# A change to a kernel

A Trainium2 kernel in raw Bass. Each change is traced through the code before it is run; then its result is given, and at the end why.

## The inputs

From the reference program:

~~~python
D_MODEL = 2048
BATCH = 1
SEQ = 256
DEPTH = 1
CTX_LEN = 256
GRID_W = 64
HEAD_DIM = 128
ATT_W = (3 * D_MODEL) // 4
N_Q_HEADS = ATT_W // HEAD_DIM
N_KV_HEADS = 4
Q_PER_KV = N_Q_HEADS // N_KV_HEADS
KV_W = N_KV_HEADS * HEAD_DIM
FNET_W = D_MODEL // 4
N_FNET_GROUPS = 4
FNET_GROUP = FNET_W // N_FNET_GROUPS
ROPE_THETA = 10000.0
ROPE_AXIS_DIM = HEAD_DIM // 2
ROPE_NFREQ = ROPE_AXIS_DIM // 2
Q_BLOCK = 128
EPS = 1e-6
OFF_Q = 0
OFF_K = OFF_Q + ATT_W
OFF_V = OFF_K + KV_W
OFF_ZA = OFF_V + KV_W
OFF_UB = OFF_ZA + ATT_W
OFF_ZB = OFF_UB + FNET_W
OFF_GA = OFF_ZB + FNET_W
OFF_GB = OFF_GA + D_MODEL
IN_W = OFF_GB + D_MODEL
R_ZA = 0
R_UB = OFF_UB - OFF_ZA
R_ZB = OFF_ZB - OFF_ZA
R_GA = OFF_GA - OFF_ZA
R_GB = OFF_GB - OFF_ZA
SB_HEADS = 16
SB_HEAD_DIM = 128
SB_BLOCK = 128
GDN_HEADS = 16
GDN_K_DIM = 128
GDN_V_DIM = 128
GDN_CONV = 4
GDN_CHUNK = 64
D_FF = -(-8 * D_MODEL // (3 * 256)) * 256
D_SB = SB_HEADS * SB_HEAD_DIM
D_GDN_K = GDN_HEADS * GDN_K_DIM
def setup_inputs(seed=0):
    out = dict(first_inputs(seed))
    for name, value in second_inputs(seed + 1).items():
        if name != "x":
            out[name + "_2"] = value
    return out
def setup_inputs(seed=0):
    import zlib
    import numpy as np
    out = dict(_drawn_inputs(seed))
    spreads = {}
    factors = {'ctx': 3.473,
     'b_ada': 8.0,
     'norm_g': 8.0,
     'q_norm_g': 8.0,
     'k_norm_g': 8.0,
     'final_g': 5.395,
     'b_mod_2': 2.756,
     'norm1_w_2': 8.0,
     'q_norm_w_2': 26.307,
     'k_norm_w_2': 28.749,
     'o_norm_w_2': 8.0,
     'norm2_w_2': 8.0}
    for name, (base, spread) in spreads.items():
        noise = np.random.default_rng([zlib.crc32(name.encode()), seed]).standard_normal(out[name].shape)
        drawn = base * np.exp(spread * noise) if base else spread * noise
        out[name] = __import__('jax').numpy.asarray(drawn.astype(out[name].dtype))
    for name, factor in factors.items():
        out[name] = (out[name] * factor).astype(out[name].dtype)
    return out
~~~

## The kernel

This version passes the check below. Parts that the changes do not touch are left out, as marked.

~~~python
from contextlib import ExitStack
import numpy as np
import concourse.bass as bass
from concourse import mybir
F32 = mybir.dt.float32
F32R = mybir.dt.float32r
ALU = mybir.AluOpType
ACT = mybir.ActivationFunctionType
AX = mybir.AxisListType
P = 128
D = 2048
T = 256
M = T // P
KT = D // P
W = 512
G4 = W // P
CK = 2
EPS = 1e-6
# ... lines 19 to 31 left out
RAW = 6
# ... lines 33 to 39 left out
ADA_VE = 4
# ... lines 41 to 44 left out
    def __init__(self, phase, o, chunks, src, buf, k0, kind, dst=None):
        self.phase, self.o, self.chunks, self.src, self.buf, self.k0 = phase, o, chunks, src, buf, k0
        self.kind, self.dst = kind, dst
class Track:
    def __init__(self, eng, items):
        self.eng, self.items, self.steps, self.due = eng, list(items), None, None
# ... lines 51 to 64 left out
class Chain:
    def __init__(self, eng, sem):
        self.eng, self.sem, self.n = eng, sem, 0
    def __call__(self, ins):
        self.n += 1
        ins.then_inc(self.sem, 1)
        self.eng.wait_ge(self.sem, self.n)
def plan(stripes):
    n = f = mg = res = 0
    evs, stores = [], [0, 0]
    for idx, st in enumerate(stripes):
        st.idx, st.bank, st.n0 = idx, 2 * (idx % 2), n
        n += st.chunks
        st.end = n
        st.f, st.mg = f, mg
        if st.kind in ("store", "rows"):
            st.ev, st.slot = len(evs), len(evs) % 2
            st.prev = evs[st.ev - 2] if st.ev >= 2 else None
            evs.append(st)
# ... lines 84 to 89 stand in the diff
        f += st.kind in ("up", "mb", "mp")
        mg += st.kind in ("mb", "mp")
    return n
def program(nc, a, y_out, dram):
    ctx = ExitStack()
    with ctx:
        def sb(name, shape, dt=F32):
            return ctx.enter_context(nc.sbuf_tensor(name, shape, dt))
        sems = {}
        class Sems:
            def __getitem__(self, name):
                if name not in sems:
                    sems[name] = ctx.enter_context(nc.semaphore(name))
                return sems[name]
        s = Sems()
        ps = ctx.enter_context(nc.psum_tensor("ps", [P, 8, 512], F32))
# ... lines 106 to 110 left out
        c.ident, c.upper, c.strict, c.levels = (consts[k] for k in ("ident", "upper", "strict", "levels"))
        c.mask, c.dft_d, c.dft_n, c.rope = (consts[k] for k in ("mask", "dft_d", "dft_n", "rope"))
        c.c_cols, c.b_ada, c.b_vec = (consts[k] for k in ("c_cols", "b_ada", "b_vec"))
        c.g1, c.g2, c.g3, c.q_g, c.k_g = (consts[k] for k in ("g1", "g2", "g3", "q_g", "k_g"))
# ... lines 115 to 117 left out
        sc_tmp = sb("sc_tmp", [P, 3, KT])
        mod1 = sb("mod1", [P, 4 * ADA_TE, 2])
        modv = sb("modv", [P, 4 * (ADA_VE + 24)])
        A = sb("A", [P, 4, KT])
        stat = sb("stat", [P, 8])
        neghalf = sb("neghalf", [P, 32])
        qgs = sb("qgs", [P, HD])
# ... lines 125 to 131 stand in the diff
        hT = [sb("hT_hi", [P, KT, T], F32R), sb("hT_lo", [P, KT, T], F32R)]
        ost = sb("ost", [P, 2, M, W])
# ... lines 134 to 139 stand in the diff
            E = one.enter_context(nc.sbuf_tensor("E", [P, 4, D], F32))
        ff_sig, ff_row, mg_tmp = E[:, 0, 0:M * W], E[:, 1, 0:M * W], E[:, 1, M * W:]
        mg_gate = [E[:, 2 + h].rearrange("p (k m n) -> p k m n", k=2, m=M) for h in range(2)]
        ARENA = 48 * 256 + 4 * D
        arena = sb("arena", [P, ARENA])
        braw = arena[:, KT * T:KT * T + KT * 2 * NH2].rearrange("p (t n) -> p t n", t=KT)
        def carver(at=0):
# ... lines 147 to 156 left out
                                   **{k: d for k, d in zip(names[1:], dims[1:])})
            return take
        def bank(b, n=512):
# ... lines 160 to 166 stand in the diff
        def cols_of(t, col):
            return t.rearrange("(m p) n -> p m n", p=P)[:, :, col:col + W]
        SC = KT // CK
        S = []
        at_chunk = {}
        def stripe(phase, chunks, src, buf, k0, kind, dst=None):
            o = sum(st.phase == phase for st in S)
# ... lines 174 to 177 left out
            stripe("ctx", SC, tile_of(a["w_kv"], k * W), fT, 0, "store", cols_of(dram.pc, k * W))
# ... lines 179 to 184 left out
            st = stripe("out1", SC, tile_of(a["w_out"], k * W), hT, 0, "rows")
# ... lines 186 to 207 left out
            st = stripe("dnb", 2 * FB, tile_of(a["w_down_2"], k * W, FA * W), fT, 0, "rows")
# ... lines 209 to 211 left out
        B = at_chunk["in2"]
        RING0 = ADA_TE * SC
        MC = SC
        def turns_of(phase):
            return [st for st in S if st.phase == phase and st.kind in ("gate", "ma", "mp")]
        def wait(eng, sem, value):
            if value > 0:
                eng.wait_ge(sem, value)
# ... lines 220 to 228 stand in the diff
                eng.wait_ge(s["ff_ev"], 2 * st.f + 1 + (st.kind == "up"))
        MODS = [(tile_of(w_ada, 2 * D + j * W), 0) for j in range(ADA_VE)] + [(tile_of(w_mod, j * W), 2) for j in range(24)]
        FFB = at_chunk["ffa"]
        mod_from = [(0, 2), (14, 2), (28, 2), (42, 3), (62, 3), (82, 3), (102, 3), (122, 3), (146, 2), (162, 2), (178, 2),
                    (194, 2)]
        mod_from += [(B + at, 2) for at in (2, 18, 54, 95, 136, 177, 204, 222, 240, 258, 276, 294)]
        mod_from += [(FFB + at, 2) for at in (4, 24, 44, 64)]
        mod_at, sum_at = {}, {}
        for j, (base, step) in enumerate(mod_from):
            base = max(base, max(sum_at, default=-1) + 1)
# ... lines 239 to 245 left out
        def load_chunk(sp, n):
            slot = (RING0 + n) % RAW
# ... lines 248 to 252 left out
            st, kc = of_chunk[n]
            sp.dma_start(raw[:, slot], st.src(kc)).then_inc(s[f"raw{slot}"], 16)
        def load_mod(sp, beat):
            if beat in mod_at:
                j, mk = mod_at[beat]
                wait(sp, s["mod_ve"], j * KT + (mk - 1) * CK)
# ... lines 259 to 266 stand in the diff
                sp.dma_start(mp(y_out[0])[:, :, st.o * W:(st.o + 1) * W], E[:, 0:2, st.o * W:(st.o + 1) * W]).then_inc(
                    s["out_st"], 16)
        def stream_sp(sp, items):
# ... lines 270 to 282 left out
        def split_hi(act, n):
            use, slot = divmod(RING0 + n, RAW)
            act.wait_ge(s[f"raw{slot}"], 16 * (use + 1))
            wait(act, s["pe"], n - HL + 1)
            nc.scalar.copy(w_hi[:, n % HL], raw[:, slot]).then_inc(s["hi"], 1)
        def split_lo(dve, n):
            slot = (RING0 + n) % RAW
            dve.wait_ge(s["hi"], n + 1)
# ... lines 291 to 303 stand in the diff
            if st.o == 0:
                dve.wait_ge(s["gr_act"], 4 * ((st.res - 1) // 4 + 1))
# ... lines 306 to 317 stand in the diff
                split_hi(act, n)
            for beat in range(CHUNKS):
                if beat + HL < CHUNKS:
# ... lines 321 to 328 stand in the diff
                    side.run(beat)
                if beat + 1 in hooks:
                    hooks[beat + 1](act)
        def stream_dve(dve, items, hooks):
# ... lines 333 to 335 left out
            for beat in range(CHUNKS):
                if beat in mod_at:
                    mod_dve(dve, *mod_at[beat])
                if beat + HL < CHUNKS:
# ... lines 340 to 349 stand in the diff
                        merge_dve(dve, st)
                for side in sides:
                    side.run(beat)
                if beat in sum_at:
                    j = sum_at[beat]
                    dve.wait_ge(s["mod_sum"], j + 1)
                    nc.vector.tensor_tensor(modv[:, j * G4:(j + 1) * G4], bank(S[of_chunk[beat][0].idx - 1].bank, G4),
                                            c.b_vec[:, j * G4:(j + 1) * G4], ALU.add).then_inc(s["mod_ev"], 1)
# ... lines 358 to 363 stand in the diff
                pe.wait_ge(s["fn_lo"], M)
            if st.phase == "out1":
                pe.wait_ge(s["ff_lo"], M * (kc // 2 + 1))
            if st.phase == "pb2" and kc == 0:
                pe.wait_ge(s["t_lo"], T_AT["ob"] + 8)
            if st.phase == "ab2":
                pe.wait_ge(s["t_lo"], T_AT["oa"] + M * (kc // 2 + 1))
            if st.phase == "out2":
                pe.wait_ge(s["ff_lo"], M * (4 + kc // 2 + 1))
            if st.phase == "dna":
                pe.wait_ge(s["ff_lo"], M * (8 + kc // 2 + 1))
            if st.phase == "dnb":
                pe.wait_ge(s["ff_lo"], M * (8 + FA + kc // 2 + 1))
        def stream_pe(pe, items, hooks):
            sides = [Track(pe, l) for l in items]
            summed = 0
            for n, (st, kc) in enumerate(of_chunk):
                if n in hooks:
                    hooks[n](pe)
                if kc == 0:
                    if st.idx >= 2:
                        freed(pe, S[st.idx - 2])
                    wait(pe, s["mod_ev"], summed)
# ... lines 387 to 401 left out
                if n in sum_at:
                    pe.wait_ge(s["mod_ve"], (sum_at[n] + 1) * KT)
# ... lines 404 to 412 left out
        def mod_dve(dve, j, mk):
            done = j * KT
            dve.wait_ge(s[f"mraw{mk % 2}"], 16 * (j * (MC // 2) + mk // 2 + 1))
            for t in range(CK):
                kt = mk * CK + t
                col = silu_c[:, MODS[j][1], kt:kt + 1]
                wait(dve, s["mod_ve"], done + kt)
                if kt == 0:
                    wait(dve, s["mod_sum"], j)
                    ins = nc.vector.tensor_scalar(macc[:], mraw[:, mk % 2, t], col, None, ALU.mult)
                else:
                    ins = nc.vector.scalar_tensor_tensor(macc[:], mraw[:, mk % 2, t], col, macc[:], ALU.mult,
# ... lines 425 to 493 left out
        def ep_act(act, st):
            f = st.f
            yield 0
            for m in range(M):
                act.wait_ge(s["ff_t"], 2 * f + m + 1)
                nc.scalar.copy(ep_to(st, 0, m), bank(4 + m).rearrange("p (j t) -> p j t", j=G4)).then_inc(s["ff_hi"], 1)
# ... lines 500 to 506 left out
        for phase in ("ab1", "ab2", "ffa", "ffb"):
# ... lines 508 to 511 left out
        def ada_load(sp, i):
            for k in range(MC):
                n = i * MC + k
                wait(sp, s["ada_pe"], n - RAW + 1)
                sp.dma_start(raw[:, n % RAW], tile_of(w_ada, i * W)(k)).then_inc(s[f"raw{n % RAW}"], 16)
        def ada_pe(pe):
            pe.wait_ge(s["silu"], 1)
            def pair_of_stripes(i):
                for h in range(2):
                    wait(pe, s["ada_row"], 2 * i)
                    for k in range(MC):
                        use, slot = divmod((2 * i + h) * MC + k, RAW)
                        pe.wait_ge(s[f"raw{slot}"], 16 * (use + 1))
# ... lines 525 to 535 left out
        def ada_act(act):
            for i in range(ADA_TE // 2):
                for h in range(2):
                    act.wait_ge(s["ada_pe"], MC * (2 * i + h + 1))
                    nc.scalar.copy(ada_row[:, (2 * i + h) * W:(2 * i + h + 1) * W], ps[0:2, h, :]).then_inc(s["ada_row"], 1)
        def tr_pe(pe, g, rows):
            wait(pe, s["t_lo"], g - 1)
# ... lines 543 to 548 left out
        def tr_dst(buf, name, g):
            m, q = divmod(g - T_AT[name], 4)
            if name == "oa":
                q, m = divmod(g - T_AT[name], M)
            return buf[:, q * G4:(q + 1) * G4, m * P:(m + 1) * P]
        def tr_act(act, name, g, buf, scaled):
# ... lines 555 to 561 stand in the diff
            q = (g - T_AT[name]) % 4
            for j in range(G4):
                kt = q * G4 + j
                ins = nc.vector.tensor_scalar(aff[:, g % 2, j * P:(j + 1) * P],
                                              bank(4 + g % 2)[:, j * P:(j + 1) * P],
                                              a_col[:, kt:kt + 1], b_col[:, kt:kt + 1], ALU.mult, ALU.add)
            ins.then_inc(s["t_aff"], 1)
        def tr_dve_lo(dve, name, g, buf, scaled):
            dve.wait_ge(s["t_hi"], g + 1)
            nc.vector.tensor_tensor(tr_dst(buf[1], name, g), tr_src(g, scaled),
                                    tr_dst(buf[0], name, g).bitcast(F32), ALU.subtract).then_inc(s["t_lo"], 1)
        def tr_rows_act(act, name, m, buf, scaled):
            for g in range(T_AT[name] + 4 * m, T_AT[name] + 4 * m + 4):
                tr_act(act, name, g, buf, scaled)
        def tr_rows_dve(dve, name, m, buf, ab=None):
            g0 = T_AT[name] + 4 * m
            if ab is not None:
                tr_dve_affine(dve, name, g0, *ab)
            for g in range(g0, g0 + 4):
                if ab is not None and g + 1 < g0 + 4:
                    tr_dve_affine(dve, name, g + 1, *ab)
                tr_dve_lo(dve, name, g, buf, ab is not None)
# ... lines 584 to 586 left out
        def rows(t, m, col=0):
            return t[m * P:(m + 1) * P, col:col + D]
# ... lines 589 to 604 left out
        def load_rows(sp, name, m):
            for nm, mm, slot, src in LOADS:
                if (nm, mm) == (name, m):
                    sp.dma_start(row_at(slot), src(m)).then_inc(s[f"row{slot}"], 16)
        def loaded(eng, name, m, slot):
            n = next(k for k, (nm, mm, sl, _) in enumerate(LOADS) if (nm, mm, sl) == (name, m, slot))
            eng.wait_ge(s[f"row{slot}"], 16 * sum(l[2] == slot for l in LOADS[:n + 1]))
        R_AT = {("x", 0): 0, ("x", 1): 1, ("ctx", 0): 2, ("ctx", 1): 3, ("r1a", 0): 4, ("r1a", 1): 5, ("r1b", 0): 6,
                ("r1b", 1): 7, ("r2", 0): 8, ("r2", 1): 9}
        def square_act(act, key, src, junk):
            r = R_AT[key]
            wait(act, s["rms_ss"], r)
            nc.scalar.activation(junk, src, ACT.Square, accum_out=stat[:, r % 2:r % 2 + 1]).then_inc(s["rms_ss"], 1)
# ... lines 618 to 624 left out
        def rms_pool(pool, key):
            r = R_AT[key]
            pool.wait_ge(s["rms_ms"], r + 1)
            nc.gpsimd.tensor_tensor(stat[:, 4 + r % 2:5 + r % 2], stat[:, 2 + r % 2:3 + r % 2], neghalf[:, 0:1],
                                    ALU.pow).then_inc(s["rms_rs"], 1)
        def gate_row_dve(no, col, base=False):
            def steps(dve, i):
                for g in range(4):
                    yield g
                    n = 4 * no + g
                    wait(dve, s["gr_pe"], n - 1)
                    for j in range(G4):
                        ins = nc.vector.tensor_scalar(aff[:, g % 2, j * P:(j + 1) * P], c.ident[:],
                                                      modv[:, col + 4 * g + j:col + 4 * g + j + 1], None, ALU.mult)
                    ins.then_inc(s["gr_dve"], 1)
                for m in range(M if base else 0):
                    yield 6 + 2 * m
                    dve.wait_ge(s["gr_act"], 4 * (no + 1))
                    loaded(dve, "final", m, m)
                    nc.vector.tensor_tensor(E[:, m], E[:, m], E[:, 3], ALU.mult).then_inc(s["base"], 1)
                    dve.wait_ge(s["base"], 2 * m + 1)
                    loaded(dve, "final2", m, 2)
                    nc.vector.tensor_tensor(E[:, m], E[:, m], E[:, 2], ALU.add).then_inc(s["base"], 1)
                if base:
                    dve.wait_ge(s["base"], 4)
            return steps
        def gate_row_pe(no):
            def steps(pe, i):
                for g in range(4):
                    yield g + 1
                    n = 4 * no + g
                    pe.wait_ge(s["gr_dve"], n + 1)
                    wait(pe, s["gr_act"], n - 1)
                    for j in range(G4):
                        mm = pe.matmul(bank(6 + g % 2)[:, j * P:(j + 1) * P], ones[:], aff[:, g % 2, j * P:(j + 1) * P],
                                       start=True, stop=True)
                    mm.then_inc(s["gr_pe"], 1)
            return steps
        def gate_row_act(no):
            def steps(act, i):
                for g in range(4):
                    yield g + 1
                    act.wait_ge(s["gr_pe"], 4 * no + g + 1)
                    nc.scalar.copy(E[:, 3, g * W:(g + 1) * W], bank(6 + g % 2)).then_inc(s["gr_act"], 1)
            return steps
        def resid_sp(sp, k):
# ... lines 671 to 686 left out
        at = Bag()
        at.e1, at.p, at.pT, at.o = take(6 * HD), take(2, 512), take(2, 512), take(M, QPK, HD)
        at.qT, at.kT, at.v, at.z = take(QPK * T), take(2 * T), take(4, HD), take(M, QPK, HD)
        at.ss, at.ms, at.rs, at.mx, at.sm, at.rr = take(16), take(16), take(16), take(8), take(8), take(8)
        at.qk, at.t1, at.t2 = take(10, HD), take(10, HD), take(8, HD)
# ... lines 692 to 713 left out
        def bm(v, n):
            return v.unsqueeze(1).to_broadcast([P, n, v.shape[1]])
        gT_src = pair(4)[:, 0:QPK * T].rearrange("p (n t) -> p n t", n=QPK)
        def attn_dve(chain):
# ... lines 718 to 721 left out
            def steps(dve, i):
# ... lines 723 to 738 left out
                for h in range(2):
                    for m in range(M):
                        x = at.qk[:, 3 * m:3 * m + 3]
                        sn = c.rope[:, 1, m:m + 1].rearrange("p n (a h f) -> p n a h f", a=2, h=2)[:, 0, :, h]
# ... lines 743 to 933 left out
        BETA, LOGG, GC, GE, EGC, KDEC, BEG, GTMP = range(8)
# ... lines 935 to 956 left out
        def ba_act(chain):
            def steps(act, i):
                nc.scalar.preload_act_table_set(EXPLN)
                yield 0
                act.wait_ge(s["ba_ld"], 16)
                nc.scalar.copy(b_hi[:], braw).then_inc(s["ba_split"], 1)
                yield 2
                act.wait_ge(s["ba_pe"], 1)
                ba = bank(4, 64).rearrange("p (m k n) -> p k m n", m=M, k=2)
                nc.scalar.activation(gd[:, BETA].rearrange("p (m n) -> p m n", m=M), ba[:, 0], ACT.Exp,
                                     scale=-1.0).then_inc(s["ba_a"], 1)
                yield 4
                act.wait_ge(s["ba_v"], 1)
                chain(nc.scalar.activation(gcol(GTMP), gcol(LOGG), ACT.Abs))
                chain(nc.scalar.activation(gcol(GTMP), gcol(GTMP), ACT.Exp, scale=-1.0))
                nc.scalar.activation(gcol(GTMP), gcol(GTMP), ACT.Ln, bias=1.0)
                nc.scalar.activation(gd[:, EGC, 0:NH2], c.a_log[:], ACT.Exp).then_inc(s["ba_a"], 1)
                yield 8
                act.wait_ge(s["ba_v"], 2)
                nc.scalar.activation(gcol(EGC), gcol(GC), ACT.Exp)
                nc.scalar.activation(gcol(KDEC), gcol(KDEC), ACT.Exp).then_inc(s["ba_a"], 1)
            return steps
        def ba_dve(chain):
            def steps(dve, i):
                vec = nc.vector
                yield 1
                dve.wait_ge(s["ba_split"], 1)
                vec.tensor_tensor(b_lo[:], braw, b_hi[:].bitcast(F32), ALU.subtract).then_inc(s["ba_split"], 1)
                yield 3
                dve.wait_ge(s["ba_a"], 1)
                ba = bank(4, 64).rearrange("p (m k n) -> p k m n", m=M, k=2)
                vec.tensor_tensor(gcol(LOGG).rearrange("p (m n) -> p m n", m=M), ba[:, 1], bm(c.dt_bias[:], M),
                                  ALU.add).then_inc(s["ba_v"], 1)
                chain(vec.tensor_scalar(gcol(BETA), gcol(BETA), 1.0, None, ALU.add))
                chain(vec.reciprocal(gcol(BETA), gcol(BETA)))
                yield 5
                dve.wait_ge(s["ba_a"], 2)
                chain(vec.scalar_tensor_tensor(gcol(LOGG), gcol(LOGG), 0.0, gcol(GTMP), ALU.max, ALU.add))
                for m in range(M):
                    ins = vec.scalar_tensor_tensor(gcol(LOGG, m), gcol(LOGG, m), -1.0, gd[:, EGC, 0:NH2], ALU.mult,
                                                   ALU.mult)
                ins.then_inc(s["ba_g"], 1)
                yield 8
                dve.wait_ge(s["ba_pe"], 2)
                chain(vec.tensor_copy(gd[:, GC:GC + 2], bank(5, 2 * NB).rearrange("p (k n) -> p k n", k=2)))
                vec.tensor_tensor(gcol(KDEC), gcol(GE), gcol(GC), ALU.subtract).then_inc(s["ba_v"], 1)
                yield 10
                dve.wait_ge(s["ba_a"], 3)
                chain(vec.tensor_tensor(gcol(BEG), gcol(BETA), gcol(EGC), ALU.mult))
            return steps
# ... lines 1007 to 1175 left out
        def gdn_act(act, i):
            A_ = nc.scalar
# ... lines 1178 to 1434 left out
        def sb_dve(dve, i):
# ... lines 1436 to 1452 left out
            SV.done(vec.scalar_tensor_tensor(bs, bz, 0.0, bl, ALU.max, ALU.add), "sp")
            SV.after(dve, i, "sp")
            for h in range(SBH):
                for lo, hi in ((0, P), (P, ZW)):
                    rev = slice(hi - 1, lo - 1 if lo else None, -1)
                    ins = vec.tensor_tensor_scan(bw[:, h, rev], bs[:, h, rev], zero[:, 0:hi - lo], 0.0, ALU.add,
# ... lines 1459 to 1471 left out
        def sb_act(act, i):
            A_ = nc.scalar
# ... lines 1474 to 1477 left out
            for r in range(NR):
                ins = A_.activation(bsq[:, r], bqk[:, r], ACT.Square, accum_out=bss[:, r:r + 1])
# ... lines 1480 to 1496 left out
        def sb_pe(pe, i):
# ... lines 1498 to 1500 left out
            pe.wait_ge(s["t_lo"], T_AT["ob"] + 8 if i < SB_TURNS - 1 else T_AT["oa"] + 6)
# ... lines 1502 to 1528 left out
        def a_cols(k):
            return (A[:, k], mod1[:, 0:KT, k]) if k < 2 else (A[:, k], modv[:, 4 * (ADA_VE + (0, 12)[k - 2]):][:, 0:KT])
        def norm_act(act, key, src, junk, ready):
            ready(act)
            square_act(act, key, src, junk)
        OUT1, AB2, OUT2, DNB = (at_chunk[k] for k in ("out1", "ab2", "out2", "dnb"))
# ... lines 1535 to 1545 left out
        def _(sp):
# ... lines 1547 to 1552 left out
            items = [(AT_AT[u] - 2 if u == 0 else AT_AT[u - 1] + 14, attn_qk_sp, u) for u in range(NKV)]
            items += [(AT_AT[u] - 2 if u == 0 else AT_AT[u - 1] + 30, attn_vz_sp, u) for u in range(NKV)]
            items += [(AT_AT[NKV - 1] + 14, fnet_sp, 0)]
# ... lines 1556 to 1562 stand in the diff
            items += [(OB_AT - 2, ob_sp, m) for m in range(M)]
            items += [(SB_AT[j] - 3 if j == 0 else SB_AT[j - 1] + 9, sb_qk_sp, j) for j in range(SB_TURNS)]
            items += [(SB_AT[j] - 3 if j == 0 else SB_AT[j - 1] + 17, sb_v_sp, j) for j in range(SB_TURNS)]
            items += [(SB_AT[j] + 15, sb_o_sp, j) for j in range(SB_TURNS)]
            items += [(SB_AT[2 * q + 1] + 16 + (q < 3), oa_sp, q) for q in range(G4)]
# ... lines 1568 to 1574 left out
        def _(pool):
            q = nc.gpsimd
            q.memset(neghalf[:], -0.5).then_inc(s["pool_set"], 1)
            q.memset(ones[:], 1.0).then_inc(s["pool_set"], 1)
            pool.wait_ge(s["pool_set"], 2)
            for m in range(M):
                rms_pool(pool, ("x", m))
# ... lines 1582 to 1601 stand in the diff
            junk = ost[:].rearrange("p a m n -> p (a m n)")
            A_ = nc.scalar
            act.dma_start(c.c_cols[:], a["c_c_cols"]).then_inc(s["c_cols"], 16)
            for name, _ in dram.consts:
# ... lines 1606 to 1613 left out
            for m in range(M):
                tr_rows_act(act, "x", m, hT, True)
            for m in range(M):
                norm_act(act, ("ctx", m), E[:, 2 + m], junk, lambda e, m=m: loaded(e, "ctx", m, 2 + m))
# ... lines 1618 to 1641 stand in the diff
        def _(dve):
            chain = Chain(dve, s["dve_chain"])
            vec = nc.vector
# ... lines 1645 to 1649 left out
            def scaled(key, src, dst, sem=None):
                rs = mean_dve(dve, key)
                ins = vec.tensor_scalar(dst, src, rs, None, ALU.mult)
                if sem:
                    ins.then_inc(s[sem], 1)
                else:
                    chain(ins)
# ... lines 1657 to 1661 left out
            for k in range(2):
                ins = vec.scalar_tensor_tensor(A[:, k], mod1[:, KT:2 * KT, k], 1.0, c.g1[:], ALU.add, ALU.mult)
            chain(ins)
            for m in range(M):
                tr_rows_dve(dve, "x", m, hT, a_cols(0))
            for m in range(M):
                scaled(("ctx", m), E[:, 2 + m], E[:, 2 + m], "n_dve")
# ... lines 1669 to 1703 stand in the diff
        def _(pe):
# ... lines 1705 to 1732 stand in the diff
    f = np.float32
    i = np.arange(P)
    ident = np.eye(P, dtype=f)
# ... lines 1736 to 1757 left out
    return dict(ident=ident, upper=upper, strict=strict, levels=np.stack(levels, 1), mask=mask,
                dft_d=dft_d.astype(f), dft_n=dft_n.astype(f), rope=rope.astype(f))
def layouts(v):
    def cols(x):
# ... lines 1762 to 1772 left out
def kernel(**inputs):
# ... lines 1774 to 1780 left out
    def put(key, arr):
        arr = _np.ascontiguousarray(arr)
        arrays[f"in_{key}"] = arr
        aps[key] = nc.dram_tensor(f"in_{key}", arr.shape, _mybir.dt.from_np(arr.dtype), kind="ExternalInput").ap()
# ... lines 1785 to 1790 left out
        elif name not in ("w_in", "w_in_2"):
            put(name, tiled(inputs[name][0]))
    w1 = inputs["w_in"][0]
    cols = []
# ... lines 1795 to 1806 left out
    dram = Bag()
    dram.consts = [(k, list(v.shape)) for k, v in small.items()]
    def scratch(name, cols):
        return nc.dram_tensor("scratch_" + name, [T, cols], F32, kind="Internal").ap()
    dram.pc, dram.p1, dram.p2 = scratch("pc", 2 * NKV * HD), scratch("p1", IN1), scratch("p2", IN2)
    dram.ya, dram.yb, dram.x2 = (scratch(n, D) for n in ("ya", "yb", "x2"))
    dram.oa, dram.ob, dram.h2 = (scratch(n, D) for n in ("oa", "ob", "h2"))
# ... lines 1814 to 1817 left out
~~~

## The check

Each version is built for the chip and then run in the instruction-level simulator with its race detector on. The run must end, and the outputs must be finite and agree with the reference within bounds. A version can fail by a data race, a semaphore race, a deadlock, NaN or inf, wrong values, a read of memory that it has not written, or a refusal by the build. The simulator fills memory that was never written with NaN and refuses most reads of bytes that still belong to an earlier tile. The race detector takes semaphore waits and drains, with what follows from them, as order. Queue order serves between TensorE's matmuls and transposes, except in the row-tile case below; on another engine it does not order a compute instruction's write after an earlier compute instruction's read, whatever the distance. It also counts as data races, when nothing orders them, two engines on one PSUM bank and 32-partition quadrant, reads included; two matmuls from different row tiles of one tiling mode into one bank and quadrant; and two Pool instructions in which different Q7 cores both read or both write the same 16 partitions, the cores being counted from each operand's start partition. A wait on an engine's compute instruction covers its earlier compute instructions. Most reads of SBUF or PSUM bytes last written under another tensor's name are refused, padding included.

## Change 1, to the kernel above

~~~diff
--- before.py
+++ after.py
@@ -84,6 +84,7 @@
             if st.kind == "store":
                 stores[st.slot] += 1
                 st.sto = stores[st.slot]
+                st.sn = sum(stores)
             else:
                 res += 1
                 st.res = res
@@ -125,7 +126,10 @@
         gd = sb("gd", [P, 8, M * NH2])
         b_hi = sb("b_hi", [P, KT, 2 * NH2], F32R)
         b_lo = sb("b_lo", [P, KT, 2 * NH2], F32R)
-        sb("pad", [P, 88])
+        nss = sb("nss", [P, 2, M, 4])
+        nms = sb("nms", [P, 2 * M])
+        nrs = sb("nrs", [P, 2 * M])
+        sb("pad", [P, 64])
         raw = sb("raw", [P, RAW, CK, W])
         w_hi = sb("w_hi", [P, HL, CK, W], F32R)
         w_lo = sb("w_lo", [P, HL, CK, W], F32R)
@@ -134,6 +138,8 @@
         mraw = sb("mraw", [P, 2, CK, W])
         macc = sb("macc", [P, W])
         aff = sb("aff", [P, 2, W])
+        norm_d = aff[:].rearrange("p k n -> p (k n)").rearrange("p (j t) -> p j t", t=T)
+        sq_junk = mraw[:, 0, 0]
         with ExitStack() as one:
             fT = [one.enter_context(nc.sbuf_tensor("fT_hi", [P, 24, T], F32R)),
                   one.enter_context(nc.sbuf_tensor("fT_lo", [P, 24, T], F32R))]
@@ -160,7 +166,7 @@
             return ps[:, b, 0:n]
         def pair(b):
             return ps[:, b:b + 2, :].rearrange("p b n -> p (b n)")
-        T_AT = {n: 8 * k for k, n in enumerate(("x", "ctx", "x2", "ob", "oa", "h2"))}
+        T_AT = {n: 8 * k for k, n in enumerate(("x", "ctx", "ob", "oa"))}
         w_ada, w_mod, w_in, w_in2 = a["w_ada"], a["w_mod_2"], a["w_in"], a["w_in_2"]
         def tile_of(w, col, row0=0):
             return lambda k: w[col // W, row0 // (CK * P) + k].rearrange("p (t n) -> p t n", t=CK)
@@ -220,9 +226,11 @@
         def landed(eng, st):
             eng.wait_ge(s[f"stored{st.slot}"], 16 * st.sto)
         def freed(eng, st):
-            if st.kind in ("store", "rows"):
-                eng.wait_ge(s["ev_act"], st.ev + 1)
-                eng.wait_ge(s["ev_dve"], st.ev + 1)
+            if st.kind == "store":
+                eng.wait_ge(s["ev_act"], st.sn)
+                eng.wait_ge(s["ev_dve"], st.sn)
+            elif st.kind == "rows":
+                eng.wait_ge(s["res_mul"], st.res)
             elif st.kind == "mb":
                 eng.wait_ge(s["mg_tmp"], st.mg + 1)
             else:
@@ -259,8 +267,8 @@
                 sp.dma_start(mraw[:, mk % 2], MODS[j][0](mk)).then_inc(s[f"mraw{mk % 2}"], 16)
         def store(sp, st):
             if st.kind == "store":
-                sp.wait_ge(s["ev_act"], st.ev + 1)
-                sp.wait_ge(s["ev_dve"], st.ev + 1)
+                sp.wait_ge(s["ev_act"], st.sn)
+                sp.wait_ge(s["ev_dve"], st.sn)
                 sp.dma_start(st.dst, ost[:, st.slot]).then_inc(s[f"stored{st.slot}"], 16)
             elif st.phase == "dnb":
                 sp.wait_ge(s["res"], st.res)
@@ -291,13 +299,18 @@
             wait(dve, s["pe"], n - HL + 1)
             nc.vector.tensor_tensor(w_lo[:, n % HL], raw[:, slot], w_hi[:, n % HL].bitcast(F32),
                                     ALU.subtract).then_inc(s["lo"], 1)
+        def staging(eng, st):
+            if st.prev is None:
+                return
+            if st.prev.kind == "store":
+                landed(eng, st.prev)
+            else:
+                eng.wait_ge(s["res"], st.prev.res)
+                if st.prev.phase == "out1":
+                    eng.wait_ge(s["sq"], 4 * st.prev.res)
         def evac(eng, st, m, copy, sem):
             eng.wait_ge(s["pe"], st.end)
-            if st.prev is not None:
-                if st.prev.kind == "store":
-                    landed(eng, st.prev)
-                else:
-                    eng.wait_ge(s["res"], st.prev.res)
+            staging(eng, st)
             copy(ost[:, st.slot, m], bank(st.bank + m)).then_inc(s[sem], 1)
         def add_rows(dve, st):
             cols = slice(st.o * W, (st.o + 1) * W)
@@ -306,12 +319,90 @@
                 if st.phase != "dnb":
                     for m in range(M):
                         loaded(dve, "resid1" if st.phase == "out1" else "resid2", m, m)
-            dve.wait_ge(s["ev_act"], st.ev + 1)
-            dve.wait_ge(s["ev_dve"], st.ev + 1)
-            nc.vector.tensor_tensor(ost[:, st.slot], ost[:, st.slot], bm(E[:, 3, cols], M), ALU.mult).then_inc(
-                s["res_mul"], 1)
+                if st.phase == "out1":
+                    loaded(dve, "resid1", 0, 2)
+            dve.wait_ge(s["pe"], st.end)
+            staging(dve, st)
+            o = ost[:, st.slot]
+            nc.vector.tensor_tensor(o, ps[:, st.bank:st.bank + M], bm(E[:, 3, cols], M), ALU.mult).then_inc(s["res_mul"], 1)
             dve.wait_ge(s["res_mul"], st.res)
-            nc.vector.tensor_tensor(E[:, 0:2, cols], E[:, 0:2, cols], ost[:, st.slot], ALU.add).then_inc(s["res"], 1)
+            if st.phase == "out1":
+                nc.vector.tensor_tensor(o, o, E[:, 0:2, cols], ALU.add).then_inc(s["res_x"], 1)
+                dve.wait_ge(s["res_x"], st.res)
+                nc.vector.tensor_tensor(E[:, 0:2, cols], o, bm(E[:, 2, cols], M), ALU.mult).then_inc(s["res"], 1)
+            else:
+                nc.vector.tensor_tensor(E[:, 0:2, cols], E[:, 0:2, cols], o, ALU.add).then_inc(s["res"], 1)
+        def square_rows(act, st):
+            cols = slice(st.o * W, (st.o + 1) * W)
+            k = st.res - 1
+            if st.phase == "out1":
+                act.wait_ge(s["res_x"], st.res)
+                for m in range(M):
+                    wait(act, s["sq"], 4 * k + m)
+                    nc.scalar.activation(sq_junk, ost[:, st.slot, m], ACT.Square,
+                                         accum_out=nss[:, 0, m, st.o:st.o + 1]).then_inc(s["sq"], 1)
+            if st.phase != "dnb":
+                act.wait_ge(s["res"], st.res)
+                done = 4 * k + 2 if st.phase == "out1" else 16 + 2 * (k - 4)
+                for m in range(M):
+                    act.wait_ge(s["sq"], done + m)
+                    nc.scalar.activation(sq_junk, E[:, m, cols], ACT.Square,
+                                         accum_out=nss[:, 1, m, st.o:st.o + 1]).then_inc(s["sq"], 1)
+        def norm_stat_dve(dve, u):
+            dve.wait_ge(s["sq"], (16, 24)[u])
+            wait(dve, s["n_rs"], 2 * u)
+            nc.vector.tensor_reduce(nms[:], nss[:].rearrange("p k m o -> p (k m) o"), AX.X, ALU.add).then_inc(s["n_v"], 1)
+            dve.wait_ge(s["n_v"], 3 * u + 1)
+            if u == 0:
+                nc.vector.tensor_scalar(nms[:], nms[:], 1.0 / D, None, ALU.mult).then_inc(s["n_v"], 1)
+                dve.wait_ge(s["n_v"], 2)
+                nc.vector.tensor_scalar(nms[:, 0:M], nms[:, 0:M], EPS, None, ALU.add).then_inc(s["n_v"], 1)
+                dve.wait_ge(s["n_v"], 3)
+                nc.vector.scalar_tensor_tensor(nms[:, M:], nms[:, 0:M], EPS, nms[:, M:], ALU.mult, ALU.add).then_inc(
+                    s["n_ms"], 1)
+            else:
+                nc.vector.tensor_scalar(nms[:, M:], nms[:, M:], 1.0 / D, EPS, ALU.mult, ALU.add).then_inc(s["n_ms"], 1)
+        def norm_pool(pool, u):
+            pool.wait_ge(s["n_ms"], u + 1)
+            nc.gpsimd.tensor_tensor(nrs[:, M:], nms[:, M:], neghalf[:, 0:M], ALU.pow).then_inc(s["n_rs"], 1)
+            if u == 0:
+                nc.gpsimd.tensor_tensor(nrs[:, 0:M], nms[:, 0:M], neghalf[:, 0:M], ALU.pow).then_inc(s["n_rs"], 1)
+        def norm_scale_dve(dve, u, q):
+            dve.wait_ge(s["n_rs"], 2 * u + 1)
+            for m in range(M):
+                ins = nc.vector.tensor_scalar(E[:, 2 + m, q * W:(q + 1) * W], E[:, m, q * W:(q + 1) * W],
+                                              nrs[:, M + m:M + m + 1], None, ALU.mult)
+            ins.then_inc(s["n_z"], 1)
+        def norm_tile(q, j):
+            return pair(4 + 2 * (q % 2))[:, j * T:(j + 1) * T]
+        def norm_pe(pe, u, q):
+            pe.wait_ge(s["n_z"], 4 * u + q + 1)
+            if q >= 2:
+                pe.wait_ge(s["n_lo"], KT * u + G4 * (q - 1))
+            for j in range(G4):
+                for m in range(M):
+                    at = q * W + j * P
+                    mm = pe.transpose(norm_tile(q, j)[:, m * P:(m + 1) * P], E[:, 2 + m, at:at + P], c.ident[:])
+            mm.then_inc(s["n_pe"], 1)
+        def norm_hi_act(act, u, q):
+            a_col, b_col = a_cols(2 + u)
+            act.wait_ge(s["n_pe"], 4 * u + q + 1)
+            act.wait_ge(s["n_a"], u + 1)
+            for j in range(G4):
+                kt = q * G4 + j
+                nc.scalar.activation(hT[0][:, kt], norm_tile(q, j), ACT.Identity, scale=a_col[:, kt:kt + 1],
+                                     bias=b_col[:, kt:kt + 1]).then_inc(s["n_hi"], 1)
+                act.wait_ge(s["n_hi"], KT * u + kt + 1)
+                wait(act, s["n_lo"], KT * u + kt - G4 + 1)
+                nc.scalar.activation(norm_d[:, kt % G4], hT[0][:, kt].bitcast(F32), ACT.Identity, scale=-1.0,
+                                     bias=b_col[:, kt:kt + 1]).then_inc(s["n_d"], 1)
+        def norm_lo_dve(dve, u, q):
+            a_col, _ = a_cols(2 + u)
+            for j in range(G4):
+                kt = q * G4 + j
+                dve.wait_ge(s["n_d"], KT * u + kt + 1)
+                nc.vector.scalar_tensor_tensor(hT[1][:, kt], norm_tile(q, j), a_col[:, kt:kt + 1], norm_d[:, kt % G4],
+                                               ALU.mult, ALU.add).then_inc(s["n_lo"], 1)
         def stream_act(act, items, hooks):
             sides = [Track(act, l) for l in items]
             for n in range(HL):
@@ -321,8 +412,10 @@
                     split_hi(act, beat + HL)
                 st = ends.get(beat)
                 if st is not None:
-                    if st.kind in ("store", "rows"):
+                    if st.kind == "store":
                         evac(act, st, 0, lambda dst, src: nc.scalar.copy(dst, src), "ev_act")
+                    elif st.kind == "rows":
+                        square_rows(act, st)
                     elif st.kind == "gate":
                         ff_gate_act(act, st)
                 for side in sides:
@@ -340,10 +433,10 @@
                     split_lo(dve, beat + HL)
                 st = ends.get(beat)
                 if st is not None:
-                    if st.kind in ("store", "rows"):
+                    if st.kind == "store":
                         evac(dve, st, 1, lambda dst, src: nc.vector.tensor_copy(dst, src), "ev_dve")
-                        if st.kind == "rows":
-                            add_rows(dve, st)
+                    elif st.kind == "rows":
+                        add_rows(dve, st)
                     elif st.kind in ("gate", "up"):
                         ff_dve(dve, st)
                     else:
@@ -358,6 +451,8 @@
                 if beat + 1 in hooks:
                     hooks[beat + 1](dve)
         def operands(pe, st, kc):
+            if st.phase in ("in2", "ffa") and st.o == 0:
+                pe.wait_ge(s["n_lo"], KT * (st.phase == "ffa") + CK * (kc + 1))
             if st.kind == "ma":
                 pe.wait_ge(s["gT_lo"], (2 * kc + 1) // QPK + 1)
             if st.kind == "mb" and kc == 0:
@@ -555,7 +650,7 @@
             act.wait_ge(s["t_aff"] if scaled else s["t_pe"], (aff_no(name, g) if scaled else g) + 1)
             nc.scalar.copy(tr_dst(buf[0], name, g), tr_src(g, scaled)).then_inc(s["t_hi"], 1)
         def aff_no(name, g):
-            return g - T_AT[name] + 8 * ("x", "ctx", "x2", "h2").index(name)
+            return g - T_AT[name] + 8 * ("x", "ctx").index(name)
         def tr_dve_affine(dve, name, g, a_col, b_col):
             dve.wait_ge(s["t_pe"], g + 1)
             wait(dve, s["t_lo"], g - 1)
@@ -1556,7 +1651,7 @@
             for st in turns_of("ab1"):
                 items.append((st.n0 - 3 if st.turn < 2 else st.n0 - 2,
                               merge_sp(dram.p1, OFF_GA, OFF_GB, st, gates_sp), st.turn))
-            items += [(OUT1 + 4, resid_sp, 1), (B + 1, ba_sp, 0)]
+            items += [(OUT1 + 4, resid_sp, 1), (B + 8, ba_sp, 0)]
             items += [(B + 30 if i == 0 else GD_AT[i - 1] + 31, gdn_sp, i) for i in range(NH2 // GB)]
             items += [(GD_AT[i] + 27, gdn_z_sp, i) for i in range(NH2 // GB)]
             items += [(GD_AT[i] + 42, gdn_o_sp, i) for i in range(NH2 // GB)]
@@ -1582,20 +1677,16 @@
             for m in range(M):
                 rms_pool(pool, ("ctx", m))
             attn_pool(pool)
-            for key in ("r1a", "r1b"):
-                for m in range(M):
-                    rms_pool(pool, (key, m))
-                if key == "r1a":
-                    for m in range(M):
-                        pool.wait_ge(s["r_x2"], m + 1)
-                        pool.dma_start(rows(dram.x2, m), E[:, m]).then_inc(s["r_st"], 16)
+            norm_pool(pool, 0)
+            for m in range(M):
+                pool.wait_ge(s["r_x2"], m + 1)
+                pool.dma_start(rows(dram.x2, m), E[:, m]).then_inc(s["r_st"], 16)
             gdn_pool(pool)
             sb_pool(pool)
+            norm_pool(pool, 1)
             pool.wait_ge(s["res"], 8)
             for m in range(M):
                 pool.dma_start(rows(dram.h2, m), E[:, m]).then_inc(s["r_st"], 16)
-            for m in range(M):
-                rms_pool(pool, ("r2", m))
         @block.scalar
         def _(act):
             chain = Chain(act, s["act_chain"])
@@ -1618,24 +1709,31 @@
             for m in range(M):
                 tr_rows_act(act, "ctx", m, fT, True)
             def norm_x1(act):
+                for q in range(2):
+                    norm_hi_act(act, 0, q)
+            def norm_h2(act):
+                for q in range(2):
+                    norm_hi_act(act, 1, q)
+            def norm_rest(act, u):
+                yield 1
+                norm_hi_act(act, u, 2)
+                yield 3
+                norm_hi_act(act, u, 3)
+            def x2_rows(act, i):
+                yield 0
+                act.wait_ge(s["n_rs"], 2)
+                act.wait_ge(s["n_z"], 4)
                 for m in range(M):
-                    norm_act(act, ("r1a", m), E[:, m], junk, lambda e: e.wait_ge(s["res"], 4))
-                for m in range(M):
-                    norm_act(act, ("r1b", m), E[:, m], junk, lambda e, m=m: e.wait_ge(s["r_x2"], m + 1))
-                for m in range(M):
-                    tr_rows_act(act, "x2", m, hT, True)
-            def norm_h2(act):
-                for m in range(M):
-                    norm_act(act, ("r2", m), E[:, m], junk, lambda e: e.wait_ge(s["res"], 8))
-                for m in range(M):
-                    tr_rows_act(act, "h2", m, hT, True)
+                    nc.scalar.mul(E[:, m], E[:, m], nrs[:, m:m + 1]).then_inc(s["r_x2"], 1)
+            def h2_stored(act, i):
+                yield 0
                 act.wait_ge(s["r_st"], 64)
             items = [(AT_AT[u], attn_act(chain), u) for u in range(NKV)] + [(FN_AT, fnet_act, 0)]
-            items += [(OUT1, gate_row_act(0), 0), (B, ba_act(chain), 0)]
+            items += [(OUT1, gate_row_act(0), 0), (B, norm_rest, 0), (B + 5, x2_rows, 0), (B + 8, ba_act(chain), 0)]
             items += [(GD_AT[i], gdn_act, i) for i in range(NH2 // GB)] + [(OB_AT + k, ob_act, k) for k in range(8)]
             sbs = [(SB_AT[j], sb_act, j) for j in range(SB_TURNS)] + [(OA_AT[q], oa_act, q) for q in range(G4)]
             items += sorted(sbs, key=lambda item: item[0])
-            items += [(OUT2, gate_row_act(1), 0), (DNB, gate_row_act(2), 0)]
+            items += [(OUT2, gate_row_act(1), 0), (FFB, norm_rest, 1), (FFB + 5, h2_stored, 0), (DNB, gate_row_act(2), 0)]
             turns = [(st.n0, merge_sig_act, st) for st in MERGES] + [(st.done + 1, ep_act, st) for st in TURNS]
             stream_act(act, [items, sorted(turns, key=lambda item: item[0])], {B: norm_x1, FFB: norm_h2})
         @block.vector
@@ -1669,35 +1767,39 @@
             for m in range(M):
                 tr_rows_dve(dve, "ctx", m, fT, a_cols(1))
             def norm_x1(dve):
-                dve.wait_ge(s["mod_ev"], ADA_VE + 8)
-                chain(vec.scalar_tensor_tensor(A[:, 2], modv[:, 4 * (ADA_VE + 4):4 * (ADA_VE + 8)], 1.0, c.g2[:],
-                                               ALU.add, ALU.mult))
-                for m in range(M):
-                    scaled(("r1a", m), E[:, m], E[:, m])
-                    loaded(dve, "resid1", 0, 2)
-                    vec.tensor_tensor(E[:, m], E[:, m], E[:, 2], ALU.mult).then_inc(s["r_x2"], 1)
-                for m in range(M):
-                    scaled(("r1b", m), E[:, m], E[:, 3 - m], "n_dve")
-                for m in range(M):
-                    tr_rows_dve(dve, "x2", m, hT, a_cols(2))
+                norm_stat_dve(dve, 0)
+                for q in range(4):
+                    norm_scale_dve(dve, 0, q)
+                for q in range(2):
+                    norm_lo_dve(dve, 0, q)
             def norm_h2(dve):
-                dve.wait_ge(s["mod_ev"], ADA_VE + 20)
-                chain(vec.scalar_tensor_tensor(A[:, 3], modv[:, 4 * (ADA_VE + 16):4 * (ADA_VE + 20)], 1.0, c.g3[:],
-                                               ALU.add, ALU.mult))
-                for m in range(M):
-                    scaled(("r2", m), E[:, m], E[:, 3 - m], "n_dve")
-                for m in range(M):
-                    tr_rows_dve(dve, "h2", m, hT, a_cols(3))
+                norm_stat_dve(dve, 1)
+                for q in range(4):
+                    norm_scale_dve(dve, 1, q)
+                for q in range(2):
+                    norm_lo_dve(dve, 1, q)
+            def norm_col(dve, u):
+                yield 0
+                dve.wait_ge(s["mod_ev"], ADA_VE + (8, 20)[u])
+                g, at = (c.g2, c.g3)[u], 4 * (ADA_VE + (4, 16)[u])
+                vec.scalar_tensor_tensor(A[:, 2 + u], modv[:, at:at + KT], 1.0, g[:], ALU.add, ALU.mult).then_inc(
+                    s["n_a"], 1)
+            def norm_rest(dve, u):
+                yield 1
+                norm_lo_dve(dve, u, 2)
+                yield 3
+                norm_lo_dve(dve, u, 3)
             def sb_zero(dve, i):
                 yield 0
                 dve.wait_ge(s["gd_st"], 16 * (NH2 // GB))
                 nc.vector.memset(zero, 0.0).then_inc(s["sb_zero"], 1)
             items = [(AT_AT[u], attn_dve(chain), u) for u in range(NKV)] + [(FN_AT, fnet_dve(chain), 0)]
-            items += [(OUT1, gate_row_dve(0, 0), 0), (B, ba_dve(chain), 0)]
+            items += [(OUT1, gate_row_dve(0, 0), 0), (max(b for b, j in sum_at.items() if j < ADA_VE + 8) + 1, norm_col, 0)]
+            items += [(B, norm_rest, 0), (B + 8, ba_dve(chain), 0)]
             items += [(GD_AT[i], gdn_dve, i) for i in range(NH2 // GB)] + [(OB_AT + k, ob_dve, k) for k in range(8)]
             sbs = [(SB_AT[j], sb_dve, j) for j in range(SB_TURNS)] + [(OA_AT[q], oa_dve, q) for q in range(G4)]
             items += [(SB_AT[0], sb_zero, 0)] + sorted(sbs, key=lambda item: item[0])
-            items += [(OUT2, gate_row_dve(1, 4 * (ADA_VE + 8)), 0), (DNB, gate_row_dve(2, 4 * (ADA_VE + 20), base=True), 0)]
+            items += [(OUT2, gate_row_dve(1, 4 * (ADA_VE + 8)), 0), (OUT2 + 6, norm_col, 1), (FFB, norm_rest, 1), (DNB, gate_row_dve(2, 4 * (ADA_VE + 20), base=True), 0)]
             turns = [(st.n0, merge_b_dve, st) for st in turns_of("ab2")] + [(st.done + 1, ep_dve, st) for st in TURNS]
             stream_dve(dve, [items, sorted(turns, key=lambda item: item[0])], {B: norm_x1, FFB: norm_h2})
         @block.tensor
@@ -1705,28 +1807,31 @@
             ada_pe(pe)
             pe.wait_ge(s["pool_set"], 2)
             norms = iter(range(1, 100))
-            def norm_pe(name, m, src):
+            def first_pe(name, m, src):
                 pe.wait_ge(s["n_dve"], next(norms))
                 tr_rows_pe(pe, name, m, src)
             for m in range(M):
-                norm_pe("x", m, E[:, m])
-            for m in range(M):
-                norm_pe("ctx", m, E[:, 2 + m])
-            pe.wait_ge(s["t_lo"], T_AT["x2"])
+                first_pe("x", m, E[:, m])
+            for m in range(M):
+                first_pe("ctx", m, E[:, 2 + m])
+            pe.wait_ge(s["t_lo"], T_AT["ob"])
             def norm_x1(pe):
-                for m in range(M):
-                    norm_pe("x2", m, E[:, 3 - m])
-                pe.wait_ge(s["t_lo"], T_AT["x2"] + 8)
+                for q in range(2):
+                    norm_pe(pe, 0, q)
             def norm_h2(pe):
-                for m in range(M):
-                    norm_pe("h2", m, E[:, 3 - m])
-                pe.wait_ge(s["t_lo"], T_AT["h2"] + 8)
+                for q in range(2):
+                    norm_pe(pe, 1, q)
+            def norm_rest(pe, u):
+                yield 1
+                norm_pe(pe, u, 2)
+                yield 3
+                norm_pe(pe, u, 3)
             items = [(AT_AT[u], attn_pe, u) for u in range(NKV)] + [(FN_AT, fnet_pe, 0)]
-            items += [(OUT1, gate_row_pe(0), 0), (B, ba_pe, 0)]
+            items += [(OUT1, gate_row_pe(0), 0), (B, norm_rest, 0), (B + 8, ba_pe, 0)]
             items += [(GD_AT[i], gdn_pe, i) for i in range(NH2 // GB)] + [(OB_AT + k, ob_pe, k) for k in range(8)]
             sbs = [(SB_AT[j], sb_pe, j) for j in range(SB_TURNS)] + [(OA_AT[q], oa_pe, q) for q in range(G4)]
             items += sorted(sbs, key=lambda item: item[0])
-            items += [(OUT2, gate_row_pe(1), 0), (DNB, gate_row_pe(2), 0)]
+            items += [(OUT2, gate_row_pe(1), 0), (FFB, norm_rest, 1), (DNB, gate_row_pe(2), 0)]
             turns = [(st.done + 1, ep_pe, st) for st in TURNS]
             stream_pe(pe, [items, turns], {B: norm_x1, FFB: norm_h2})
 def constants():
~~~

### Trace

1. Hunks in diff order.
- plan: `st.sn`, a count over stores only.
- sb: `nss`, `nms`, `nrs` are taken out of `pad` (88 to 64 words).
- `norm_d` aliases `aff`. `sq_junk = mraw[:, 0, 0]` aliases the modulation ring.
- T_AT loses "x2" and "h2".
- freed and store: stores wait `sn`, rows wait `res_mul`.
- evac/add_rows: rows are read straight from two PSUM banks by VectorE, and out1 also multiplies by E[:, 2].
- New: square_rows (`sq`), norm_stat_dve, norm_pool, norm_scale_dve, norm_pe, norm_hi_act, norm_lo_dve.
- The streams dispatch rows to square_rows on ScalarE and add_rows on VectorE.
- operands: `n_lo` waits for in2 and ffa. aff_no: index over two names.
- sp: ba_sp moves to B+8. Pool: norm_pool replaces rms_pool.
- act, dve, pe: new hooks, norm_rest, x2_rows, h2_stored, norm_col.

2. Space. nss is 2*2*4 = 16 words, nms 4, nrs 4, pad 64: 88 in total, equal to the old pad. The word count is unchanged.

3. Semaphore counts of `sn`. Each store copies m=0 on ScalarE (`ev_act`) and m=1 on VectorE (`ev_dve`), and rows no longer increment either. `sn = sum(stores)` after the increment is the one-based store number, so store and freed wait the right values. For rows, `freed` waits `res_mul >= st.res`; the multiply is the only remaining reader of the rows' result in those banks. Closed by `nc.vector.tensor_tensor(o, ps[:, st.bank:st.bank + M], ...).then_inc(s["res_mul"], 1)`, which has a single PSUM tensor input beside E in SBUF.

4. `sq` counts. Out1 stripe k=0..3: the first pair waits 4k and 4k+1, the second waits 4k+2 and 4k+3, four increments in all. The end of out1 is 16. Out2, res 5: done = 16 + 2*(4-4) = 16; res 8 gives 22 and 23, ending at 24. norm_stat_dve waits (16, 24). The waits also order successive junk writes among ScalarE instructions. Counts agree.

5. `staging`: ost slot reuse after an out1 row stripe waits `res` and `sq >= 4*prev.res`, so ScalarE's read of ost is done. E columns: for out1 the final E[:, 0:2, cols] is read by the second square after `res`, and x2_rows writes E later behind `n_rs >= 2`, which follows `sq >= 16`. This holds.

6. Who else uses `mraw[:, 0, 0]` while square_rows runs? The ring users are load_mod, `sp.dma_start(mraw[:, mk % 2], MODS[j][0](mk))`, and mod_dve, which reads `mraw[:, mk % 2, t]`. Slot 0, t=0 belongs to every even mk.
Chunk positions: SC = 16/2 = 8. KV stripes "ctx" are 1024/512 = 2, so 16 chunks. p1 holds the full 9216 columns if IN1 = IN_W, so 18 stripes and 144 chunks. ab1 has per stripe 6 chunks for the 1536 attention rows and 2 for the 512 FNet rows, times four: 32. So OUT1 is about 192 and B about 224. The stripe lines are partly left out, but the new item `(max(b for b, j in sum_at.items() if j < ADA_VE + 8) + 1, norm_col, 0)` is placed after the OUT1 item and before the B item in an ascending list, which agrees.
The twelfth entry of mod_from, j=11, is `(194, 2)`: with eight chunks at step 2 and the base raised behind the sum before it, mk=0..7 fall on beats 196, 197, 199, 200, 202, 203, 205, 206. That lies inside out1, whose stripes end near 199, 207, 215 and 223.

7. Trace stripe o=0 of out1, ending at about beat 199. VectorE does mk=2 at beat 199 (slot 0), then add_rows, which raises `res_x` to 1. ScalarE waits `res_x >= 1`, then writes mraw[:, 0, 0] four times.
VectorE's earlier read of mk=2 is ordered before that by its own `res_x` increment. Is VectorE's later read of mk=4 (beat 202) ordered after? split_lo waits `hi`, and a later split_hi follows the squares on ScalarE, so probably yes.

8. Now the DMA of mk=4 into slot 0. load_mod is printed down to its DMA, and its only wait is `wait(sp, s["mod_ve"], j * KT + (mk - 1) * CK)`, which is 11*16 + 6 = 182, met once VectorE has finished mk=2 at beat 199. It has no wait on `sq`. Could SP's other waits hold it back behind the squares? The stream_sp body is left out, but chunk loads run ahead over RAW = 6 slots, and the raw slot of chunk 202 depends on chunk 196's split, well before the squares. So SP may issue mk=4 as soon as beat 199's VectorE work on mk=2 is done, while ScalarE's first square waits only for `res_x`. DMA write and ScalarE write of the same 2 KiB per partition have no order.

9. Does any chain put the load before the squares? ScalarE never waits on `mraw0`; square_rows waits `res_x`, `sq` and `res` only. VectorE waits `mraw0` for mk=4 at beat 202, after add_rows of this stripe. So neither order is enforced. If the DMA lands first, the squares replace kt=8's weight row block and modv is wrong as well. The same question arises at stripe o=3 against j=12, mk=0 at B+2: its load waits mod_ve for 12*16 - 2 = 190, met at beat 205, again with no `sq`.

10. Remaining places, briefly. norm_hi_act and norm_lo_dve: ScalarE reads norm_tile(q, j) while VectorE reads the tile of the same bank. With G4 = 4 and T = 256, tiles j=0,1 share one bank. ScalarE at j=1 reads after `n_hi` of j=0 only; its wait on `n_lo` is kt - 3, which at kt=1 is not positive. VectorE after `n_d` of j=0 reads tile 0 in that bank. So ScalarE's Identity for j=1 and VectorE's scalar_tensor_tensor for j=0 both read bank 4 with no order. The PSUM page names reads against reads as a collision, and the check counts them. This is a second race, and it needs no left-out line.

11. Step 10 tested again: is there a wait of ScalarE on `n_lo` for kt=0 before j=1? `wait(act, s["n_lo"], KT * u + kt - G4 + 1)` gives -3 for kt=0 and -2 for kt=1, both skipped for u=0. The finding stands: the pair on bank 4, all quadrants, is unordered.

12. Weighing. Two faults of one class: ScalarE's junk writes in the live mraw ring against SP's load (out1, met first), and ScalarE with VectorE reading one PSUM bank in the pipelined norm. Wrong values could follow the first, but the race detector should meet the unordered accesses before outputs are compared. Forecast: a data race.

Verdict before the run: it fails with a data race (chance of passing: 4 in 100).

### Result

The version failed with a data race.

~~~text
RaceCondition: Single-core race (core 0)
WRITE(mraw) without proper synchronization with prior op WRITE(mraw) that updates mraw0 to 752, but this WRITE only waited on mraw0 >= 736. The prior op is SDMA packets on HWDGE queue of SP (qSPDynamicHW) engines 0,1,2,3,4,5,6,7,8,9,10,11,12,13,14,15 (#424 on engine 0).
Prior Instruction I-1095 :  SP DMACopy wait:S[mod_ve]>=182 out=[dt.float32@mraw_set:[[2048, 128], [1, 1024]]] in=[dt.float32@in_w_mod_2_set+7864320:[[1024, 128], [1, 1024]]] queue=qSPDynamicHW mode=Copy oob_is_err=True cce_op=AluOpType.bypass single_packet=False ant_dge_precooked=True  update:S[mraw0]+=16
Current Instruction I-4803 : ACT Activation wait:S[res_x]>=1 out=[dt.float32@mraw_set:[[2048, 128], [1, 512]], dt.float32@nss_set:[[16, 128], [1, 1]]] in=[dt.float32@ost_set:[[2048, 128], [1, 512]], 0, 1, 0] func=ActivationFunctionType.Square  update:S[sq]++1
~~~

## Trying a fix

Step 8 found it: I-1095 is SP's load for j=11, mk=4 (mod_ve 182, mraw0 752 = 16*47); I-4803 is the first square into `sq_junk`, ordered only behind mraw0 736. The junk needs storage ScalarE owns: `ost` after `res`. Step 10's shared-bank reads need order too.

~~~diff
--- before.py
+++ after.py
@@ -140,5 +140,4 @@
         aff = sb("aff", [P, 2, W])
         norm_d = aff[:].rearrange("p k n -> p (k n)").rearrange("p (j t) -> p j t", t=T)
-        sq_junk = mraw[:, 0, 0]
         with ExitStack() as one:
             fT = [one.enter_context(nc.sbuf_tensor("fT_hi", [P, 24, T], F32R)),
@@ -309,4 +308,6 @@
                 if st.prev.phase == "out1":
                     eng.wait_ge(s["sq"], 4 * st.prev.res)
+                elif st.prev.phase == "out2":
+                    eng.wait_ge(s["sq"], 16 + 2 * (st.prev.res - 4))
         def evac(eng, st, m, copy, sem):
             eng.wait_ge(s["pe"], st.end)
@@ -337,8 +338,8 @@
             k = st.res - 1
             if st.phase == "out1":
-                act.wait_ge(s["res_x"], st.res)
+                act.wait_ge(s["res"], st.res)
                 for m in range(M):
                     wait(act, s["sq"], 4 * k + m)
-                    nc.scalar.activation(sq_junk, ost[:, st.slot, m], ACT.Square,
+                    nc.scalar.activation(ost[:, st.slot, m], ost[:, st.slot, m], ACT.Square,
                                          accum_out=nss[:, 0, m, st.o:st.o + 1]).then_inc(s["sq"], 1)
             if st.phase != "dnb":
@@ -347,5 +348,5 @@
                 for m in range(M):
                     act.wait_ge(s["sq"], done + m)
-                    nc.scalar.activation(sq_junk, E[:, m, cols], ACT.Square,
+                    nc.scalar.activation(ost[:, st.slot, m], E[:, m, cols], ACT.Square,
                                          accum_out=nss[:, 1, m, st.o:st.o + 1]).then_inc(s["sq"], 1)
         def norm_stat_dve(dve, u):
@@ -375,5 +376,5 @@
             ins.then_inc(s["n_z"], 1)
         def norm_tile(q, j):
-            return pair(4 + 2 * (q % 2))[:, j * T:(j + 1) * T]
+            return ps[:, 4 + 2 * (q % 2) + j % 2, (j // 2) * T:(j // 2 + 1) * T]
         def norm_pe(pe, u, q):
             pe.wait_ge(s["n_z"], 4 * u + q + 1)
@@ -391,8 +392,8 @@
             for j in range(G4):
                 kt = q * G4 + j
+                wait(act, s["n_lo"], KT * u + kt - 1)
                 nc.scalar.activation(hT[0][:, kt], norm_tile(q, j), ACT.Identity, scale=a_col[:, kt:kt + 1],
                                      bias=b_col[:, kt:kt + 1]).then_inc(s["n_hi"], 1)
                 act.wait_ge(s["n_hi"], KT * u + kt + 1)
-                wait(act, s["n_lo"], KT * u + kt - G4 + 1)
                 nc.scalar.activation(norm_d[:, kt % G4], hT[0][:, kt].bitcast(F32), ACT.Identity, scale=-1.0,
                                      bias=b_col[:, kt:kt + 1]).then_inc(s["n_d"], 1)
~~~

The squares no longer touch `mraw`, so the load has no rival. `res` places them after VectorE's last use of the `ost` slot, and `staging` holds its next write behind `sq`, now for out2 too. Neighbouring tiles alternate banks, and the `n_lo` wait of kt - 1 clears tile kt - 2 in the shared bank; its producers are already issued, so no deadlock. The remaining risk is a second fault in in2, out2 or ffa, whose left-out lines cannot be traced. Chance of passing: 66 in 100.

The patched version passed the check.

The pass confirms that the squares in `ost`, held behind `res`, and the tiles on alternating banks leave no fault the check finds; it was not run on a chip. The patch cures the fault. It gives up the overlap of out1's first squares with VectorE's second multiply, since they now wait for `res` instead of `res_x`. The bank hunks and the out2 branch of `staging` were not tested alone, so no run shows that either is needed.

## Why change 1 failed

A buffer that a DMA refills may take a new writer only if the refill waits for that writer, or the writer for the refill, directly or through a chain of waits and explicit drains. The rule comes from the check, which takes semaphore waits as order, and the only wait in `load_mod` is on `mod_ve`, whose value of 182 VectorE reaches without waiting for the squares.

Before the change that was enough: in the printed lines only SP writes `mraw`, `mod_ve` orders VectorE's reads before each reload, and the norm junk went to `ost`.

A chip is exposed too: the Trainium skill's overview page calls unsynchronised access a real hazard, and a square landing after the DMA would replace kt=8's weights (not run).

The trace in hindsight. The forecast was right, and steps 6 to 9 decided it.

Step 9's "stripe o=3 against j=12" was not reached by the failing run. That load's wait of 190 is met at beat 205, but SP's chunk loads issued before it may hold it later, and the `stream_sp` lines that place it are left out, so whether the squares of an earlier stripe are exposed to it too is not settled.

Steps 6 and 8 rested on left-out lines, the stripe list and `stream_sp`; the message settles that SP issued this load unordered with the squares.

Step 10's second fault, two readers of bank 4, holds by the PSUM page; no run reported it. The patched version lacks it: neighbouring tiles lie in different banks, and ScalarE reads a tile only once `n_lo` counts the earlier tile of the same bank.

To carry over. When discarded output is moved into a buffer that another stream refills by DMA, check that waits order the refill and the new writer too, in one direction or the other, and not only the refill and the old reader. When two engines access one PSUM bank, reads included, check their order by bank and 32-partition quadrant, not by tile.
